# A change to a kernel

A Trainium2 kernel in Tile. Each change is traced through the code before it is run; then its result is given, and at the end why.

## The inputs

From the reference program:

~~~python
D_MODEL = 1024
BATCH = 1
SEQ = 1024
DEPTH = 2
GRID_W = 64
CTX_LEN = 256
N_MOD = 6
EPS = 1e-6
MLA_HEADS = 8
MLA_NOPE = 64
MLA_ROPE = 32
MLA_V = 64
MLA_Q_LORA = 256
MLA_KV_LORA = 128
ROPE_BASE = 10000.0
Q_BLOCK = 128
CONV_CH = 256
CONV_K = 31
HY_CH = 256
HY_ORDER = 2
HY_SHORT_K = 3
HY_EMB = 33
HY_BANDS = 16
HY_HID = 64
HY_DECAY_SLOW = 3.07
HY_DECAY_FAST = 15.35
MLA_OUT = MLA_HEADS * MLA_V
MIX_WIDTH = MLA_OUT + CONV_CH + HY_CH
OFF_KV = MLA_Q_LORA
OFF_CONV = OFF_KV + MLA_KV_LORA + MLA_ROPE
OFF_HY = OFF_CONV + 2 * CONV_CH
IN_COLS = OFF_HY + (HY_ORDER + 1) * HY_CH
N_EXPERTS = 16
EXPERT_FF = 1024
CAPACITY_FACTOR = 2
kernel_name = 'hybrid_mla_conformer_hyena_ec_block'
~~~

The reference program's inputs, by name, type and shape:

~~~text
x: float32 [1, 1024, 1024]
c: float32 [1, 1024]
ctx: float32 [1, 256, 1024]
c_ctx: float32 [1024]
mod_w: float32 [2, 1024, 6144]
mod_b: float32 [2, 6144]
norm1_g: float32 [2, 1024]
w_in: float32 [2, 1024, 1696]
q_a_g: float32 [2, 256]
w_q_b: float32 [2, 256, 768]
kv_a_g: float32 [2, 128]
w_kv_b: float32 [2, 128, 1024]
conv_dw_w: float32 [2, 31, 256]
conv_dw_b: float32 [2, 256]
conv_ln_g: float32 [2, 256]
conv_ln_b: float32 [2, 256]
hy_short_w: float32 [2, 3, 768]
hy_short_b: float32 [2, 768]
hy_w1: float32 [2, 33, 64]
hy_b1: float32 [2, 64]
hy_w2: float32 [2, 64, 64]
hy_b2: float32 [2, 64]
hy_w3: float32 [2, 64, 1024]
hy_sin_freq: float32 [2, 2, 64]
hy_decay: float32 [2, 256]
hy_skip: float32 [2, 2, 256]
group_norm_g: float32 [2, 1024]
w_out: float32 [2, 1024, 1024]
norm2_g: float32 [2, 1024]
router_w: float32 [2, 1024, 16]
w_gate: float32 [2, 16, 1024, 1024]
w_up: float32 [2, 16, 1024, 1024]
w_down: float32 [2, 16, 1024, 1024]
final_norm_g: float32 [1024]
~~~

## The kernel

This version passes the check below. Parts that the changes do not touch are left out, as marked.

~~~python
import math
from contextlib import ExitStack
import numpy as np
import concourse.bass as bass
import concourse.tile as tile
from concourse import bacc as _bacc
from concourse import mybir
from concourse.bass_utils import run_bass_kernel_spmd as _run
from concourse.masks import make_identity
F32 = mybir.dt.float32
F32R = mybir.dt.float32r
U32 = mybir.dt.uint32
AF = mybir.ActivationFunctionType
ALU = mybir.AluOpType
AX = mybir.AxisListType
EPS = 1e-6
ATT_SCALE = 96.0 ** -0.5
PADW = 15 + 1024 + 15 + 256 + 15
def _bc(ap, n):
    return bass.AP(tensor=ap.tensor, offset=ap.offset, ap=[[0, n]] + [list(x) for x in ap.ap])
class Kernel:
    def __init__(self, nc, tc, A, out, es, dbg=None):
        self.nc, self.tc, self.A, self.out, self.dbg = nc, tc, A, out, dbg or {}
        self.T, self.S, self.V, self.G = nc.tensor, nc.scalar, nc.vector, nc.gpsimd
        self.pp = None
        self.dp = es.enter_context(tc.tile_pool(name="dram", bufs=1, space=bass.MemoryType.DRAM))
        self.cp = es.enter_context(tc.tile_pool(name="const", bufs=1))
        self.n = 0
    def pool(self, es, name, bufs=2):
        return es.enter_context(self.tc.tile_pool(name=name, bufs=bufs, reuse_waits="tile"))
    def banks(self, es, **tags):
        assert sum(tags.values()) <= 8
        self.n += 1
        pool = es.enter_context(self.tc.tile_pool(name=f"psum{self.n}", bufs=1, space=bass.MemoryType.PSUM, reuse_waits="tile"))
        def ps(tag, shape=(128, 512)):
            self.n += 1
            return pool.tile(list(shape), F32, name=f"{tag}{self.n}", tag=tag, bufs=tags[tag])
        return ps
    def t(self, pool, shape, dt, tag, bufs=None):
        self.n += 1
        return pool.tile(list(shape), dt, name=f"{tag}_{self.n}", tag=tag, bufs=bufs)
    def dump(self, name, ap):
        if name in self.dbg:
            self.nc.sync.dma_start(self.dbg[name], ap)
    def hilo(self, hi, lo, src):
        self.S.activation(hi, src, AF.Copy)
        self.V.tensor_tensor(lo, src, hi.bitcast(F32), ALU.subtract)
    def mm3(self, out, ah, al, bh, bl, first, last):
        mm = self.T.matmul
        mm(out, ah, bh, start=first, stop=False, skip_group_check=True)
        mm(out, ah, bl, start=False, stop=False, skip_group_check=True)
        mm(out, al, bh, start=False, stop=last, skip_group_check=True)
    def mm(self, out, a, b, first=True, last=True):
        self.T.matmul(out, a, b, start=first, stop=last, skip_group_check=True)
    def rsqrt(self, out, ss):
        n = out.shape[-1]
        self.G.tensor_scalar(out, ss, EPS, None, ALU.add)
        self.G.tensor_tensor(out, out, self.mhalf[: out.shape[0], :n], ALU.pow)
    def consts(self):
        nc, A, cp = self.nc, self.A, self.cp
# ... lines 61 to 64 left out
        self.ones = self.t(cp, [128, 32], F32, "ones")
# ... lines 66 to 80 left out
        self.yd = [self.t(d, [8, 128, 1280], F32, f"yd{l}") for l in range(2)]
        self.xd = [self.t(d, [1280 - 256 * l, 1024], F32, f"xd{l}") for l in range(2)]
        self.hd = [self.t(d, [1280 - 256 * l, 1024], F32, f"hd{l}") for l in range(2)]
    def mod(self, l):
        nc, A = self.nc, self.A
        with ExitStack() as es:
            P = self.pool(es, f"mod{l}", 2)
            ps = self.banks(es, acc=4, row=2)
            for v in range(6):
                acc = [ps("acc") for _ in range(2)]
# ... lines 91 to 114 left out
    def sin(self, P, out, x, n):
        V = self.V
        k = self.t(P, [64, n], F32, "sk")
        MAGIC = 12582912.0
        V.tensor_scalar(k, x, 1.0 / (2 * math.pi), MAGIC, ALU.mult, ALU.add)
        V.tensor_scalar(k, k, -MAGIC, None, ALU.add)
        c1 = 6.28125
        c2 = float(_r12(np.float64(2 * math.pi - c1)))
        c3 = 2 * math.pi - c1 - c2
        V.scalar_tensor_tensor(x, k, -c1, x, ALU.mult, ALU.add)
        V.scalar_tensor_tensor(x, k, -c2, x, ALU.mult, ALU.add)
        V.scalar_tensor_tensor(x, k, -c3, x, ALU.mult, ALU.add)
        V.tensor_scalar(x, x, 3.1415925, -3.1415925, ALU.min, ALU.max)
        self.S.activation(out, x, AF.Sin)
    def filters(self, l):
        nc, A, S, V, G = self.nc, self.A, self.S, self.V, self.G
        nts = 10 if l == 0 else 8
        npos = 128 * nts
        with ExitStack() as es:
            P = self.pool(es, f"filt{l}", 1)
# ... lines 135 to 155 left out
            for k in range(2):
                K = 33 if k == 0 else 64
# ... lines 158 to 191 left out
            def spectra(lo_t, nk, gdst, units, mats, nrmp, n):
# ... lines 193 to 224 left out
                for u, (nm, ex, m, kind, unit) in enumerate(units):
                    W = self.t(P, [128, 2, nk, 128], F32R, "fw", bufs=3)
# ... lines 227 to 266 left out
    def win(self, l, M):
        nc, A, S, V, G = self.nc, self.A, self.S, self.V, self.G
        last = l == 1
        with ExitStack() as es:
            H = self.pool(es, f"hT{l}", 1)
# ... lines 272 to 276 left out
            with ExitStack() as es2:
                P = self.pool(es2, f"qkv{l}", 2)
# ... lines 279 to 289 left out
                for g0, g1 in ((0, 4), (4, 8), (8, 10)):
                    ctx = g0 == 8
                    N = 128 * (g1 - g0)
                    xs = []
                    for i in range(g0, g1):
# ... lines 295 to 305 left out
                        V.tensor_scalar(x, x, r, None, ALU.mult)
                        xs.append(x)
                    a, b = (2, 3) if ctx else (0, 1)
                    for k in range(8):
                        p = ps("t")
                        for i, x in enumerate(xs):
                            self.T.transpose(p[:, 128 * i:128 * i + 128], x.rearrange("p (f k) -> p k f", k=8)[:, k, :], self.ident)
                        sl = slice(128 * g0, 128 * g0 + N)
                        v = self.t(P, [128, 512], F32, "hv", bufs=3)
                        S.activation(hh[:, k, sl], p[:, :N], AF.Identity, bias=cols[:, b, k:k + 1], scale=cols[:, a, k:k + 1])
                        V.tensor_scalar(v[:, :N], p[:, :N], cols[:, a, k:k + 1], cols[:, b, k:k + 1], ALU.mult, ALU.add)
                        V.tensor_tensor(hl[:, k, sl], v[:, :N], hh[:, k, sl].bitcast(F32), ALU.subtract)
                    noq = ctx and last
                    c0 = 256 if noq else 0
                    tq = [None if noq and f < 2 else ps("q") for f in range(4)]
                    for i in range(g0, g1):
                        p = ps("mm")
                        for k in range(8):
                            self.mm3(p[:, c0:448], hh[:, k, 128 * i:128 * i + 128], hl[:, k, 128 * i:128 * i + 128],
                                     wh[:, k, c0:448], wl[:, k, c0:448], k == 0, k == 7)
                        st = self.t(P, [128, 2], F32, "st2", bufs=4)
                        r = self.t(P, [128, 2], F32, "rst2", bufs=4)
                        jk = self.t(P, [128, 256], F32, "junk2")
                        u = self.t(P, [128, 448], F32, "uqkv")
                        if not noq:
                            S.activation(jk, p[:, 0:256], AF.Square, scale=1.0 / 16, accum_out=st[:, 0:1])
                        S.activation(jk[:, 0:128], p[:, 256:384], AF.Square, scale=128.0 ** -0.5, accum_out=st[:, 1:2])
                        self.rsqrt(r[:, int(noq):2], st[:, int(noq):2])
                        if not noq:
                            S.activation(u[:, 0:256], p[:, 0:256], AF.Copy, scale=r[:, 0:1])
                        S.activation(u[:, 256:384], p[:, 256:384], AF.Copy, scale=r[:, 1:2])
                        if ctx:
                            V.tensor_copy(u[:, 384:416], p[:, 384:416])
# ... lines 339 to 343 left out
                        for f in range(4):
                            if tq[f] is None:
                                continue
                            w = 128 if f < 3 else 32
                            self.T.transpose(tq[f][0:w, 128 * j:128 * j + 128], u[:, 128 * f:128 * f + w], self.ident)
                    for f in range(3):
                        if tq[f] is None:
                            continue
                        dh, dl = (M["qh"][:, f, sl], M["ql"][:, f, sl]) if f < 2 else (M["kvh"][:, sl], M["kvl"][:, sl])
                        S.activation(dh, tq[f][:, :N], AF.Copy, scale=gq[:, f:f + 1])
                        V.scalar_tensor_tensor(dl, tq[f][:, :N], gq[:, f:f + 1], dh.bitcast(F32), ALU.mult, ALU.subtract)
                    self.hilo(M["krh"][64:96, sl], M["krl"][64:96, sl], tq[3][0:32, :N])
            with ExitStack() as es2:
                P = self.pool(es2, f"wfm{l}", 2)
                ps = self.banks(es2, mm=8)
                sc = self.t(P, [128, 6, 4], F32, "scols", bufs=1)
                nc.sync.dma_start(sc, A["hy_short"][l])
                pad = M["pad"]
                V.memset(pad, 0.0)
                chunks = [(0, 512), (512, 512)] + ([] if last else [(1024, 256)])
                th = None
                for m in range(10):
                    wr = self.t(P, [128, 8, 128], F32, "wfr")
                    nc.sync.dma_start(wr, A["w_fm"][l][m])
                    wh = self.t(P, [128, 8, 128], F32R, "wfh")
                    wl = self.t(P, [128, 8, 128], F32R, "wfl")
                    self.hilo(wh, wl, wr)
                    pss = []
                    for c, N in chunks:
                        p = ps("mm")
                        for k in range(8):
                            self.mm3(p[:, :N], wh[:, k, :], wl[:, k, :], hh[:, k, c:c + N], hl[:, k, c:c + N], k == 0, k == 7)
                        pss.append(p)
                    if m in (0, 2):
                        th = self.t(P, [128, 1280], F32, "th")
                        for (c, N), p in zip(chunks, pss):
                            S.activation(th[:, c:c + N], p[:, :N], AF.Tanh, scale=0.5)
                    elif m in (1, 3):
                        for (c, N), p in zip(chunks, pss):
                            o = 15 + c if c < 1024 else 30 + c
                            V.scalar_tensor_tensor(pad[:, m // 2, o:o + N], th[:, c:c + N], 1.0, p[:, :N], ALU.add, ALU.mult)
                    else:
                        h = m - 4
# ... lines 387 to 399 left out
    def conv(self, l, M, P, ps):
        nc, A, S, V, G = self.nc, self.A, self.S, self.V, self.G
        last = l == 1
        nt = 8 if last else 10
        n = 1024 if last else 1024 + 15 + 256
        w = self.t(P, [128, 2, 35], F32, "cw", bufs=1)
        nc.sync.dma_start(w, A["conv_cols"][l])
        w2 = self.t(P, [128, 2, 35], F32, "cw2", bufs=1)
        V.tensor_scalar(w2, w, 0.5, None, ALU.mult)
        pad = M["pad"]
        acc = []
        for ct in range(2):
            a = self.t(P, [128, 1295], F32, f"cacc{ct}", bufs=1)
            V.tensor_scalar(a[:, :n], pad[:, ct, 0:n], w2[:, ct, 0:1], w[:, ct, 31:32], ALU.mult, ALU.add)
            for k in range(1, 31):
                V.scalar_tensor_tensor(a[:, :n], pad[:, ct, k:k + n], w2[:, ct, k:k + 1], a[:, :n], ALU.mult, ALU.add)
            acc.append(a)
        for i in range(nt):
            o = 128 * i if i < 8 else 1039 + 128 * (i - 8)
            p = ps("p")
            for ct in range(2):
                self.T.transpose(p[:, 128 * ct:128 * ct + 128], acc[ct][:, o:o + 128], self.ident)
            bs = self.t(P, [128, 6], F32, "bs")
            mv = self.t(P, [128, 2], F32, "mv")
            r = self.t(P, [128, 1], F32, "cr")
            V.bn_stats(bs, p[:, 0:256])
            V.bn_aggr(mv, bs)
            self.rsqrt(r, mv[:, 1:2])
            xh = self.t(P, [128, 256], F32, "cxh")
            V.tensor_scalar(xh, p[:, 0:256], mv[:, 0:1], r, ALU.subtract, ALU.mult)
            pb = ps("p", (128, 2, 128))
            zz = self.t(P, [128, 2, 128], F32, "czz")
            for ct in range(2):
                self.T.transpose(pb[:, ct, :], xh[:, 128 * ct:128 * ct + 128], self.ident)
            for ct in range(2):
                S.activation(zz[:, ct, :], pb[:, ct, :], AF.Identity, bias=w2[:, ct, 33:34], scale=w2[:, ct, 32:33])
            th = self.t(P, [128, 2, 128], F32, "cth")
            y = self.t(P, [128, 2, 128], F32, "cy")
            S.activation(th, zz, AF.Tanh)
            V.scalar_tensor_tensor(y, th, 1.0, zz, ALU.add, ALU.mult)
            nc.sync.dma_start(self.yd[l][4:6, :, 128 * i:128 * i + 128].rearrange("c p t -> p c t"), y)
    def mla(self, l, M):
        nc, A, S, V, G = self.nc, self.A, self.S, self.V, self.G
        last = l == 1
        with ExitStack() as es:
            P = self.pool(es, f"mla{l}", 2)
            C = self.pool(es, f"conv{l}", 2)
            ps = self.banks(es, s=3, o=2, den=1, p=2)
            tab = self.t(P, [128, 1280], F32, "tab", bufs=1)
            nc.sync.dma_start(tab, A["k_tab"])
            seld = self.t(P, [128, 2, 128], F32, "seld", bufs=1)
            nc.sync.dma_start(seld, A["k_seld"])
            K, Q, QC = [], [], []
            for s in range(2):
                kh = self.t(P, [128, 1280], F32R, f"Kh{s}", bufs=1)
                kl = self.t(P, [128, 1280], F32R, f"Kl{s}", bufs=1)
                V.memset(kh[96:128, :].bitcast(F32), 1.0)
                V.memset(kl[96:128, :].bitcast(F32), 0.0)
                S.activation(kh[64:96, :], M["krh"][64:96, :].bitcast(F32), AF.Copy)
                S.activation(kl[64:96, :], M["krl"][64:96, :].bitcast(F32), AF.Copy)
                K.append((kh, kl))
                qh = self.t(P, [128, 1024], F32R, f"Qh{s}", bufs=1)
                ql = self.t(P, [128, 1024], F32R, f"Ql{s}", bufs=1)
                V.memset(ql[96:128, :].bitcast(F32), 0.0)
                Q.append((qh, ql))
                if not last:
                    qh = self.t(P, [128, 256], F32R, f"QCh{s}", bufs=1)
                    ql = self.t(P, [128, 256], F32R, f"QCl{s}", bufs=1)
                    V.memset(ql[96:128, :].bitcast(F32), 0.0)
                    QC.append((qh, ql))
            wr = self.t(P, [128, 512], F32, "wvr", bufs=1)
            nc.sync.dma_start(wr, A["w_v"][l])
            wh = self.t(P, [128, 512], F32R, "wvh", bufs=1)
            wl = self.t(P, [128, 512], F32R, "wvl", bufs=1)
            self.hilo(wh, wl, wr)
            Vt = self.t(P, [128, 10, 512], F32, "Vt", bufs=1)
            for i in range(10):
                p = ps("p")
                s = slice(128 * i, 128 * i + 128)
                self.mm3(p, M["kvh"][:, s], M["kvl"][:, s], wh, wl, True, True)
                S.activation(Vt[:, i, :], p, AF.Copy)
            for hp in range(4):
                wr = self.t(P, [128, 128], F32, "wkr")
                nc.sync.dma_start(wr, A["w_k"][l][hp])
                wh = self.t(P, [128, 128], F32R, "wkh")
                wl = self.t(P, [128, 128], F32R, "wkl")
                self.hilo(wh, wl, wr)
                for c, N in ((0, 512), (512, 512), (1024, 256)):
                    p = ps("p")
                    s = slice(c, c + N)
                    self.mm3(p[:, :N], wh, wl, M["kvh"][:, s], M["kvl"][:, s], True, True)
                    for j in range(2):
                        self.hilo(K[j][0][0:64, s], K[j][1][0:64, s], p[64 * j:64 * j + 64, :N])
                for j in range(2):
                    hd = 2 * hp + j
                    wr = self.t(P, [128, 2, 128], F32, "wqr")
                    nc.sync.dma_start(wr, A["w_q"][l][hd])
                    wh = self.t(P, [128, 2, 128], F32R, "wqh")
                    wl = self.t(P, [128, 2, 128], F32R, "wql")
                    self.hilo(wh, wl, wr)
                    for c, N in ((0, 512), (512, 512), (1024, 256))[: 2 if last else 3]:
                        p = ps("p")
                        s = slice(c, c + N)
                        for k in range(2):
                            self.mm3(p[:, :N], wh[:, k, :], wl[:, k, :], M["qh"][:, k, s], M["ql"][:, k, s], k == 0, k == 1)
                        tq = self.t(P, [96, 512], F32, "tq")
                        dh, dl = (Q[j][0][0:96, s], Q[j][1][0:96, s]) if c < 1024 else (QC[j][0][0:96, :], QC[j][1][0:96, :])
                        if c < 1024:
                            t2 = self.t(P, [96, 512], F32, "tq2")
                            V.tensor_tensor(tq, p[0:96, :], tab[0:96, s], ALU.mult)
                            V.tensor_tensor(t2[64:96, :], p[96:128, :], tab[96:128, s], ALU.mult)
                            G.tensor_tensor(tq[64:96, :], tq[64:96, :], t2[64:96, :], ALU.add)
                            self.hilo(dh, dl, tq)
                        else:
                            self.hilo(dh, dl, p[0:96, :N])
                self.attend(P, ps, l, hp, K, Q, Vt, seld, 1024, range(10), 0)
                if not last:
                    self.attend(P, ps, l, hp, K, QC, Vt, seld, 256, range(8, 10), 1024)
            self.conv(l, M, C, ps)
        self.dump(f"yd{l}", self.yd[l])
    def attend(self, P, ps, l, hp, K, Q, Vt, seld, nq, kts, base):
        nc, A, S, V, G = self.nc, self.A, self.S, self.V, self.G
        k0, nk = 128 * kts[0], 128 * len(kts)
        qt = nq // 128
        kch = [(c, min(512, k0 + nk - c)) for c in range(k0, k0 + nk, 512)]
        qch = [(c, min(512, nq - c)) for c in range(0, nq, 512)]
        for j in range(2):
            mx = self.t(P, [128, 8, 3], F32, "mx")
            for q in range(qt):
                for n, (c, N) in enumerate(kch):
                    p = ps("p")
                    self.mm(p[:, :N], Q[j][0][0:96, 128 * q:128 * q + 128], K[j][0][0:96, c:c + N])
                    V.tensor_reduce(mx[:, q, n:n + 1], p[:, :N], AX.X, ALU.max)
            mz = self.t(P, [128, 8, 32], F32, "mz")
            V.memset(mz, 0.0)
            m1 = self.t(P, [128, 8], F32, "m1")
            V.tensor_reduce(m1[:, :qt], mx[:, :qt, :len(kch)], AX.X, ALU.max)
            V.tensor_scalar(mz[:, :qt, 0], m1[:, :qt], -1.0, None, ALU.mult)
            for c, N in qch:
                p = ps("p")
                for q in range(c // 128, (c + N) // 128):
                    self.T.transpose(p[0:32, 128 * q - c:128 * q - c + 128], mz[:, q, :], self.ident)
                S.activation(Q[j][0][96:128, c:c + N], p[0:32, :N], AF.Copy)
        oacc = [ps("o") for _ in qch]
        den = ps("den")
        nq2 = len(qch)
        for kt in kts:
            pts = []
            for ci, (c, N) in enumerate(qch):
                for j in range(2):
                    p = ps("s")
                    s = slice(128 * kt, 128 * kt + 128)
                    self.mm3(p[:, :N], K[j][0][:, s], K[j][1][:, s], Q[j][0][:, c:c + N], Q[j][1][:, c:c + N], True, True)
                    pt = self.t(P, [128, 512], F32, "pt", bufs=8)
                    S.activation(pt[:, :N], p[:, :N], AF.Exp, scale=ATT_SCALE)
                    pts.append((ci, j, N, pt))
            f, e = kt == kts[0], kt == kts[-1]
            for ci, j, N, pt in pts:
                hd = 2 * hp + j
                self.mm(oacc[ci][64 * j:64 * j + 64, :N], Vt[:, kt, 64 * hd:64 * hd + 64], pt[:, :N], f, e)
            if (kt - kts[0]) % 2 == 0:
                prev = pts
                continue
            for (ci, j, N, pt), (_, _, _, pv) in zip(pts, prev):
                r = 32 * (nq2 * j + ci)
                sm = self.t(P, [128, 512], F32, "psum", bufs=4)
                G.tensor_tensor(sm[:, :N], pv[:, :N], pt[:, :N], ALU.add)
                self.mm(den[r:r + 32, :N], self.ones, sm[:, :N], kt == kts[1], e)
        rows = 64 * nq2
        N = qch[0][1]
        rd = self.t(P, [128, 512], F32, "rd")
        V.reciprocal(rd[:rows, :N], den[:rows, :N])
        for ci, (c, N) in enumerate(qch):
            p = ps("p")
            sd = seld[:rows, ci, :] if nq2 == 2 else self.seldc[:rows, :]
            self.mm(p[:, :N], sd, rd[:rows, :N])
            bc = self.t(P, [128, 512], F32, "bc")
            S.activation(bc[:, :N], p[:, :N], AF.Copy)
            o = self.t(P, [128, 512], F32, "ao")
            V.tensor_tensor(o[:, :N], oacc[ci][:, :N], bc[:, :N], ALU.mult)
            nc.sync.dma_start(self.yd[l][hp][:, base + c:base + c + N], o[:, :N])
    def hyena(self, l):
        nc, A, S, V, G = self.nc, self.A, self.S, self.V, self.G
        last = l == 1
        n = 1024 if last else 1280
        with ExitStack() as es:
            P = self.pool(es, f"hy{l}", 2)
            ps = self.banks(es, t=2, x=2, acc=4)
            D = {}
            for nm, k, m in (("C45", 4, 512), ("S45", 4, 512), ("C2", 2, 256), ("C4", 2, 256), ("S2", 2, 256), ("S4", 2, 256),
                             ("C2i", 2, 256), ("S2i", 2, 256)):
                d = self.t(P, [128, 2, k, m], F32R, f"d{nm}", bufs=1)
                G.dma_start(d, A[f"k_{nm}"])
                D[nm] = d
            if not last:
                dc = self.t(P, [128, 2, 6, 128], F32R, "dctx", bufs=1)
                G.dma_start(dc, A["k_dctx"])
# ... lines 597 to 599 left out
            def transposed(src, nb, tag):
                hi = self.t(P, [128, nb, 256], F32R, tag + "h", bufs=1)
                lo = self.t(P, [128, nb, 256], F32R, tag + "l", bufs=1)
                for b in range(0, nb, 2):
                    w = min(2, nb - b)
                    p = ps("t", (128, 2, 256))
                    for t in range(w):
                        for ct in range(2):
                            self.T.transpose(p[:, t, 128 * ct:128 * ct + 128], src[ct][:, 128 * (b + t):128 * (b + t) + 128], self.ident)
                    self.hilo(hi[:, b:b + w, :], lo[:, b:b + w, :], p[:, :w, :])
                return hi, lo
            def product(px, gt):
                x = px.rearrange("p (s c) -> p s c", s=2)
                m1 = self.t(P, [128, 2, 256], F32, "m1y")
                m2 = self.t(P, [128, 2, 256], F32, "m2y")
                V.tensor_tensor(m1, x, gt[:, 0:2, :], ALU.mult)
                V.tensor_tensor(m2, x[:, ::-1, :], gt[:, 2:4, :], ALU.mult)
                G.tensor_tensor(m1, m1, m2, ALU.add)
                yh = self.t(P, [128, 2, 256], F32R, "yh")
                yl = self.t(P, [128, 2, 256], F32R, "yl")
                self.hilo(yh, yl, m1)
                return yh, yl
            y = [z[:, 0, :], z[:, 1, :]]
            for o in range(2):
                sg = {"e": [], "o": [], "ee": [], "eo": [], "oe": [], "oo": []}
                for ct in range(2):
                    f = {}
                    for nm, src, h in (("e", None, 512), ("o", None, 512), ("ee", "e", 256), ("eo", "e", 256), ("oe", "o", 256), ("oo", "o", 256)):
                        s = y[ct] if src is None else f[src]
                        d = self.t(P, [128, h], F32, "f" + nm)
                        V.tensor_tensor(d, s[:, 0:h], s[:, 2 * h - 1:h - 1:-1], ALU.add if nm[-1] == "e" else ALU.subtract)
                        f[nm] = d
                        sg[nm].append(d)
                dt = {nm: transposed(sg[nm], 4 if len(nm) == 1 else 2, "t" + nm) for nm in ("ee", "oo", "eo", "oe", "o", "e")}
                def forward(p, s, Dm, j, data, nb):
                    for b in range(nb):
                        self.mm3(p[:, 256 * s:256 * s + 256], Dm[:, 0, b, 128 * j:128 * j + 128], Dm[:, 1, b, 128 * j:128 * j + 128],
                                 data[0][:, b, :], data[1][:, b, :], b == 0, b == nb - 1)
                def load_g(u, gd):
                    g = self.t(P, [128, 4, 256], F32, "gt", bufs=3)
                    nc.sync.dma_start(g, gd[u, o])
                    return g
                pe = [ps("acc") for _ in range(2)]
                oe = [ps("acc") for _ in range(2)]
# ... lines 644 to 655 left out
                EO = []
# ... lines 657 to 669 left out
                pP = [ps("acc") for _ in range(2)]
                pQ = [ps("acc") for _ in range(2)]
# ... lines 672 to 703 left out
                    pq = [ps("acc") for _ in range(2)]
# ... lines 705 to 727 left out
    def wout(self, l, R):
        nc, A, S, V, G = self.nc, self.A, self.S, self.V, self.G
        last = l == 1
        nt = 8 if last else 10
        with ExitStack() as es:
            P = self.pool(es, f"wo{l}", 2)
# ... lines 734 to 831 left out
        nc, A, S, V, G = self.nc, self.A, self.S, self.V, self.G
# ... lines 833 to 869 left out
    def moe(self, l, R):
        nc, A, S, V, G = self.nc, self.A, self.S, self.V, self.G
        last = l == 1
        with ExitStack() as es:
            P = self.pool(es, f"moe{l}", 2)
# ... lines 875 to 885 left out
            E = [dict() for _ in range(16)]
# ... lines 887 to 920 left out
            def tokens(e):
# ... lines 922 to 930 left out
                if not last:
# ... lines 932 to 935 left out
                    S.activation(d["xc"].rearrange("p a b -> p (a b)"), p[:, 0:256], AF.Copy)
            def weights(nm, e, kh):
                w = self.t(P, [128, 4, 1024], F32, "raw", bufs=4)
                nc.sync.dma_start(w, A[nm][l, e].rearrange("(p k) n -> p k n", k=8)[:, 4 * kh:4 * kh + 4, :])
                return w
            def product(w, kh, x, accs):
                for q in range(2):
                    wh = self.t(P, [128, 2, 1024], F32R, "mwh", bufs=3)
                    wl = self.t(P, [128, 2, 1024], F32R, "mwl", bufs=3)
                    for kk in range(2):
                        self.hilo(wh[:, kk], wl[:, kk], w[:, 2 * q + kk, :])
                    for kk in range(2):
                        k = 4 * kh + 2 * q + kk
                        for c in range(2):
                            d = slice(512 * c, 512 * c + 512)
                            self.mm3(accs[c], x[0][:, k, :], x[1][:, k, :], wh[:, kk, d], wl[:, kk, d], k == 0, k == 7)
            def up(e, kh):
                d = E[e]
                if kh == 0:
                    d["acc"] = [[ps("acc") for _ in range(2)] for _ in range(2)]
                d["raw"] = []
                for m, nm in enumerate(("w_gate", "w_up")):
                    w = weights(nm, e, kh)
                    d["raw"].append(w)
                    product(w, kh, d["x"], d["acc"][m])
            def up_ctx(e, kh):
                d = E[e]
                if kh == 0:
                    d["pc"] = ps("cx")
                for kk in range(4):
                    k = 4 * kh + kk
                    for m in range(2):
                        for c in range(2):
                            r = 32 * (2 * m + c)
                            self.mm(d["pc"][r:r + 32, :], d["xc"][:, k, :], d["raw"][m][:, kk, 512 * c:512 * c + 512], k == 0, k == 7)
# ... lines 971 to 977 left out
                    V.tensor_tensor(h[:, s], sg, d["acc"][1][c], ALU.mult)
# ... lines 979 to 1031 left out
            for e in range(17):
                if e < 16:
                    if e < 15:
                        fetch(e + 1)
                    up(e, 0)
                    if not last:
                        up_ctx(e, 0)
                if e > 0:
                    hidden(e - 1)
                    if not last:
                        hidden_ctx(e - 1)
                    down(e - 1)
                if e < 16:
                    up(e, 1)
                    if not last:
                        up_ctx(e, 1)
                    if e < 15:
                        tokens(e + 1)
        self.dump(f"xo{l}", self.xd[l])
    def final(self):
        nc, A, S, V, G = self.nc, self.A, self.S, self.V, self.G
        with ExitStack() as es:
            P = self.pool(es, "fin", 3)
# ... lines 1055 to 1067 left out
    def run(self, stop=None):
# ... lines 1069 to 1072 left out
        for l in range(2):
            self.mod(l)
            self.filters(l)
            with ExitStack() as es:
                MP = self.pool(es, f"mix{l}", 1)
                M = {"qh": self.t(MP, [128, 2, 1280], F32R, "qh"), "ql": self.t(MP, [128, 2, 1280], F32R, "ql"),
                     "kvh": self.t(MP, [128, 1280], F32R, "kvh"), "kvl": self.t(MP, [128, 1280], F32R, "kvl"),
                     "krh": self.t(MP, [128, 1280], F32R, "krh"), "krl": self.t(MP, [128, 1280], F32R, "krl"),
                     "pad": self.t(MP, [128, 2, PADW], F32, "pad")}
                self.win(l, M)
                if stop == f"win{l}":
                    return
                self.mla(l, M)
                if stop == f"mla{l}":
# ... lines 1087 to 1090 left out
            with ExitStack() as es:
                RP = self.pool(es, f"rt{l}", 1)
                R = {"lg": self.t(RP, [128, 10, 16], F32, "lg"), "aff": self.t(RP, [128, 10, 16], F32, "aff"),
# ... lines 1094 to 1102 left out
def _r12(a):
    m, e = np.frexp(a)
    return np.ldexp(np.rint(np.ldexp(m, 12)), e - 12).astype(np.float32)
def _parts(a):
    hi = _r12(a)
    lo = _r12(a - hi.astype(np.float64))
    return hi, lo
def _mat(a):
    t, f = a.shape
    return np.stack([p.reshape(t // 128, 128, f).transpose(1, 0, 2) for p in _parts(a)], axis=1).copy()
def _constants():
    pi = np.pi
    k = {}
    ii = np.arange
    s2 = np.zeros((128, 2), np.float32)
    s16 = np.zeros((128, 16), np.float32)
    for r in range(128):
        if r % 32 < 2:
# ... lines 1121 to 1123 left out
    k["k_sel2"], k["k_sel16"] = s2, s16
    sd = np.zeros((128, 2, 128), np.float32)
    sdc = np.zeros((128, 128), np.float32)
    for j in range(2):
        for c in range(2):
# ... lines 1129 to 1131 left out
    k["k_iota"] = np.tile(ii(1, 129, dtype=np.float32), (128, 1))
    k["k_tid"] = ii(1280, dtype=np.float32).reshape(10, 128).T.copy()
    k["k_half"] = np.repeat(ii(2, dtype=np.float32), 32)[:, None].copy()
    row, col = np.repeat(ii(16, dtype=np.float32), 64), np.tile(ii(64, dtype=np.float32), 16)
    inv = np.float32(10000.0) ** (-ii(0, 16, 2, dtype=np.float32) / np.float32(16))
    ang = np.stack([row[:, None] * inv, col[:, None] * inv], axis=1).astype(np.float32)
    cos, sin = np.cos(ang), np.sin(ang)
    cr = np.stack([cos, cos], axis=2).reshape(1024, 32)
    sr = np.stack([-sin, sin], axis=2).reshape(1024, 32)
    tab = np.zeros((128, 1280), np.float32)
    tab[0:96] = 1
    tab[64:96, :1024] = cr.T
    tab[96:128, :1024] = sr.T
    k["k_tab"] = tab
    k["k_ropek"] = np.stack([x.reshape(8, 128, 32).transpose(1, 0, 2) for x in (cr, sr)], axis=1).copy()
    zs, ts = [], []
    for n in (1024, 256):
        f32 = np.float32
        t = np.linspace(0.0, 1.0, n, dtype=f32)
        w = (f32(2.0 * math.pi) * ii(n, dtype=f32) / f32(n)).astype(f32)
# ... lines 1152 to 1155 left out
        pos = np.concatenate([a, np.where(a == 0, n // 2, n - a)])
        zs.append(z[pos].T)
        ts.append(-t[pos].reshape(n // 128, 128).T)
    k["k_zT"] = np.concatenate(zs, axis=1).copy()
    k["k_tneg"] = np.concatenate(ts, axis=1).copy()
    def filt(n, blocks, k2):
# ... lines 1162 to 1167 left out
        for kk in even + odd + [k2]:
            outs.append(cosm(kk))
        for kk in even:
            outs.append(sinm(kk))
        for kk in odd:
            m = sinm(kk)
            m[0] = -np.where(((kk - 1) // 2) % 2 == 0, 1.0, -1.0)
            outs.append(m)
        return np.stack([_mat(m) for m in outs])
    even = [4 * ii(128), 4 * (128 + ii(128)), 4 * ii(128) + 2, 4 * (128 + ii(128)) + 2]
# ... lines 1178 to 1184 left out
    k["k_filtc"] = filt(256, (even, odd), k2)
    er = np.zeros((2, 3, 128), np.float32)
    er[0, 0], er[0, 1], er[0, 2] = 1, -1, 1
    er[1, 0] = er[1, 2] = np.where(ii(128) % 2 == 0, 1, -1)
    er[1, 2, 0] = 1
    k["k_er"] = er
    def dct(h):
        t, m = ii(h)[:, None], ii(h)[None]
        c4 = np.cos(pi * (((2 * t + 1) * (2 * m + 1)) % (8 * h)) / (4 * h))
        s4 = np.sin(pi * (((2 * t + 1) * (2 * m + 1)) % (8 * h)) / (4 * h))
        c2 = np.cos(pi * (((2 * t + 1) * m) % (4 * h)) / (2 * h))
        mm = np.where(m == 0, h, m)
        s2 = np.sin(pi * (((2 * t + 1) * mm) % (4 * h)) / (2 * h))
        c2i, s2i = c2.T.copy(), s2.T.copy()
        c2i[0] *= 0.5
        s2i[0] *= 0.5
        return c4, s4, c2, s2, c2i, s2i
# ... lines 1202 to 1204 left out
    for nm, m in (("C4", c4), ("S4", s4), ("C2", c2), ("S2", s2), ("C2i", c2i), ("S2i", s2i)):
# ... lines 1206 to 1209 left out
_SWAP = np.concatenate([np.concatenate([ii + 8 + np.arange(8), ii + np.arange(8)]) for ii in (0, 16)])
def arrays(**I):
    I = {k: np.ascontiguousarray(np.asarray(v)) for k, v in I.items()}
    L = 2
# ... lines 1214 to 1219 left out
    kr = 384
# ... lines 1221 to 1242 left out
def kernel(**inputs):
    a = arrays(**inputs)
    nc = _bacc.Bacc("TRN2", target_bir_lowering=False, num_devices=1)
    A = {n: nc.dram_tensor(f"in_{n}_dram", v.shape, mybir.dt.from_np(v.dtype), kind="ExternalInput").ap()
         for n, v in a.items()}
    out = nc.dram_tensor("out_0_dram", (1, 1024, 1024), F32, kind="ExternalOutput").ap()
    with tile.TileContext(nc) as tc, ExitStack() as es:
        Kernel(nc, tc, A, out.rearrange("b t f -> (b t) f"), es).run()
    r = _run(nc, [{f"in_{n}_dram": v for n, v in a.items()}], core_ids=[0])
    return r.results[0]["out_0_dram"]
~~~

## The check

Each version is built for the chip and then run in the instruction-level simulator with its race detector on. The run must end, and the outputs must be finite and agree with the reference within bounds. A version can fail by a data race, a semaphore race, a deadlock, NaN or inf, wrong values, a read of memory that it has not written, or a refusal by the build. The simulator fills memory that was never written with NaN and refuses most reads of bytes that still belong to an earlier tile. Tile gives a tile its slot at its first write; tiles of one tag take their slots in the order in which the code first writes them, while other ready work may be reordered; a deadlock over slots is found when the kernel is built.

## Change 1, to the kernel above

~~~diff
--- before.py
+++ after.py
@@ -352,7 +352,8 @@
                         dh, dl = (M["qh"][:, f, sl], M["ql"][:, f, sl]) if f < 2 else (M["kvh"][:, sl], M["kvl"][:, sl])
                         S.activation(dh, tq[f][:, :N], AF.Copy, scale=gq[:, f:f + 1])
                         V.scalar_tensor_tensor(dl, tq[f][:, :N], gq[:, f:f + 1], dh.bitcast(F32), ALU.mult, ALU.subtract)
-                    self.hilo(M["krh"][64:96, sl], M["krl"][64:96, sl], tq[3][0:32, :N])
+                    S.activation(M["kr"][64:96, sl], tq[3][0:32, :N], AF.Copy)
+                    V.tensor_tensor(M["kr"][96:128, sl], tq[3][0:32, :N], M["kr"][64:96, sl].bitcast(F32), ALU.subtract)
             with ExitStack() as es2:
                 P = self.pool(es2, f"wfm{l}", 2)
                 ps = self.banks(es2, mm=8)
@@ -407,13 +408,15 @@
         w2 = self.t(P, [128, 2, 35], F32, "cw2", bufs=1)
         V.tensor_scalar(w2, w, 0.5, None, ALU.mult)
         pad = M["pad"]
-        acc = []
+        acc = [self.t(P, [128, 1295], F32, f"cacc{ct}", bufs=1) for ct in range(2)]
         for ct in range(2):
-            a = self.t(P, [128, 1295], F32, f"cacc{ct}", bufs=1)
-            V.tensor_scalar(a[:, :n], pad[:, ct, 0:n], w2[:, ct, 0:1], w[:, ct, 31:32], ALU.mult, ALU.add)
-            for k in range(1, 31):
-                V.scalar_tensor_tensor(a[:, :n], pad[:, ct, k:k + n], w2[:, ct, k:k + 1], a[:, :n], ALU.mult, ALU.add)
-            acc.append(a)
+            a = acc[ct]
+            for k in range(31):
+                if k == 0:
+                    V.tensor_scalar(a[:, :n], pad[:, ct, 0:n], w2[:, ct, 0:1], w[:, ct, 31:32], ALU.mult, ALU.add)
+                else:
+                    V.scalar_tensor_tensor(a[:, :n], pad[:, ct, k:k + n], w2[:, ct, k:k + 1], a[:, :n], ALU.mult, ALU.add)
+                yield
         for i in range(nt):
             o = 128 * i if i < 8 else 1039 + 128 * (i - 8)
             p = ps("p")
@@ -425,7 +428,7 @@
             V.bn_stats(bs, p[:, 0:256])
             V.bn_aggr(mv, bs)
             self.rsqrt(r, mv[:, 1:2])
-            xh = self.t(P, [128, 256], F32, "cxh")
+            xh = self.t(P, [128, 256], F32, "cxh", bufs=1)
             V.tensor_scalar(xh, p[:, 0:256], mv[:, 0:1], r, ALU.subtract, ALU.mult)
             pb = ps("p", (128, 2, 128))
             zz = self.t(P, [128, 2, 128], F32, "czz")
@@ -433,96 +436,115 @@
                 self.T.transpose(pb[:, ct, :], xh[:, 128 * ct:128 * ct + 128], self.ident)
             for ct in range(2):
                 S.activation(zz[:, ct, :], pb[:, ct, :], AF.Identity, bias=w2[:, ct, 33:34], scale=w2[:, ct, 32:33])
-            th = self.t(P, [128, 2, 128], F32, "cth")
-            y = self.t(P, [128, 2, 128], F32, "cy")
+            th = self.t(P, [128, 2, 128], F32, "cth", bufs=1)
             S.activation(th, zz, AF.Tanh)
-            V.scalar_tensor_tensor(y, th, 1.0, zz, ALU.add, ALU.mult)
-            nc.sync.dma_start(self.yd[l][4:6, :, 128 * i:128 * i + 128].rearrange("c p t -> p c t"), y)
+            V.scalar_tensor_tensor(zz, th, 1.0, zz, ALU.add, ALU.mult)
+            nc.sync.dma_start(self.yd[l][4:6, :, 128 * i:128 * i + 128].rearrange("c p t -> p c t"), zz)
+            yield
     def mla(self, l, M):
         nc, A, S, V, G = self.nc, self.A, self.S, self.V, self.G
         last = l == 1
         with ExitStack() as es:
+            C = self.pool(es, f"conv{l}", 2)
             P = self.pool(es, f"mla{l}", 2)
-            C = self.pool(es, f"conv{l}", 2)
             ps = self.banks(es, s=3, o=2, den=1, p=2)
-            tab = self.t(P, [128, 1280], F32, "tab", bufs=1)
+            tab = self.t(P, [128, 1024], F32, "tab", bufs=1)
             nc.sync.dma_start(tab, A["k_tab"])
             seld = self.t(P, [128, 2, 128], F32, "seld", bufs=1)
             nc.sync.dma_start(seld, A["k_seld"])
-            K, Q, QC = [], [], []
+            D = []
             for s in range(2):
-                kh = self.t(P, [128, 1280], F32R, f"Kh{s}", bufs=1)
-                kl = self.t(P, [128, 1280], F32R, f"Kl{s}", bufs=1)
-                V.memset(kh[96:128, :].bitcast(F32), 1.0)
-                V.memset(kl[96:128, :].bitcast(F32), 0.0)
-                S.activation(kh[64:96, :], M["krh"][64:96, :].bitcast(F32), AF.Copy)
-                S.activation(kl[64:96, :], M["krl"][64:96, :].bitcast(F32), AF.Copy)
-                K.append((kh, kl))
-                qh = self.t(P, [128, 1024], F32R, f"Qh{s}", bufs=1)
-                ql = self.t(P, [128, 1024], F32R, f"Ql{s}", bufs=1)
-                V.memset(ql[96:128, :].bitcast(F32), 0.0)
-                Q.append((qh, ql))
-                if not last:
-                    qh = self.t(P, [128, 256], F32R, f"QCh{s}", bufs=1)
-                    ql = self.t(P, [128, 256], F32R, f"QCl{s}", bufs=1)
-                    V.memset(ql[96:128, :].bitcast(F32), 0.0)
-                    QC.append((qh, ql))
-            wr = self.t(P, [128, 512], F32, "wvr", bufs=1)
+                d = {"K": [], "Q": [], "QC": []}
+                for j in range(2):
+                    kh = self.t(P, [128, 1280], F32R, f"Kh{s}{j}", bufs=1)
+                    kl = self.t(P, [128, 1280], F32R, f"Kl{s}{j}", bufs=1)
+                    G.memset(kh[96:128, :].bitcast(F32), 1.0)
+                    G.memset(kl[96:128, :].bitcast(F32), 0.0)
+                    S.activation(kh[64:96, :], M["kr"][64:96, :].bitcast(F32), AF.Copy)
+                    S.activation(kl[64:96, :], M["kr"][96:128, :].bitcast(F32), AF.Copy)
+                    d["K"].append((kh, kl))
+                    for nm, n in (("Q", 1024), ("QC", 256)):
+                        if nm == "QC" and last:
+                            continue
+                        u = "" if nm == "QC" else s
+                        if nm == "QC" and s == 1:
+                            d["QC"].append(D[0]["QC"][j])
+                            continue
+                        qh = self.t(P, [128, n], F32R, f"{nm}h{u}{j}", bufs=1)
+                        ql = self.t(P, [128, n], F32R, f"{nm}l{u}{j}", bufs=1)
+                        G.memset(ql[96:128, :].bitcast(F32), 0.0)
+                        d[nm].append((qh, ql))
+                D.append(d)
+            Vt = self.t(P, [128, 10, 512], F32, "Vt", bufs=1)
+            wr = self.t(P, [128, 512], F32, "pt", bufs=8)
             nc.sync.dma_start(wr, A["w_v"][l])
-            wh = self.t(P, [128, 512], F32R, "wvh", bufs=1)
-            wl = self.t(P, [128, 512], F32R, "wvl", bufs=1)
+            wh = self.t(P, [128, 512], F32R, "pt", bufs=8)
+            wl = self.t(P, [128, 512], F32R, "pt", bufs=8)
             self.hilo(wh, wl, wr)
-            Vt = self.t(P, [128, 10, 512], F32, "Vt", bufs=1)
+            conv = self.conv(l, M, C, ps)
+            self.prepare(P, ps, l, 0, M, D[0], tab)
             for i in range(10):
                 p = ps("p")
                 s = slice(128 * i, 128 * i + 128)
                 self.mm3(p, M["kvh"][:, s], M["kvl"][:, s], wh, wl, True, True)
                 S.activation(Vt[:, i, :], p, AF.Copy)
             for hp in range(4):
-                wr = self.t(P, [128, 128], F32, "wkr")
-                nc.sync.dma_start(wr, A["w_k"][l][hp])
-                wh = self.t(P, [128, 128], F32R, "wkh")
-                wl = self.t(P, [128, 128], F32R, "wkl")
-                self.hilo(wh, wl, wr)
-                for c, N in ((0, 512), (512, 512), (1024, 256)):
-                    p = ps("p")
-                    s = slice(c, c + N)
-                    self.mm3(p[:, :N], wh, wl, M["kvh"][:, s], M["kvl"][:, s], True, True)
-                    for j in range(2):
-                        self.hilo(K[j][0][0:64, s], K[j][1][0:64, s], p[64 * j:64 * j + 64, :N])
-                for j in range(2):
-                    hd = 2 * hp + j
-                    wr = self.t(P, [128, 2, 128], F32, "wqr")
-                    nc.sync.dma_start(wr, A["w_q"][l][hd])
-                    wh = self.t(P, [128, 2, 128], F32R, "wqh")
-                    wl = self.t(P, [128, 2, 128], F32R, "wql")
-                    self.hilo(wh, wl, wr)
-                    for c, N in ((0, 512), (512, 512), (1024, 256))[: 2 if last else 3]:
-                        p = ps("p")
-                        s = slice(c, c + N)
-                        for k in range(2):
-                            self.mm3(p[:, :N], wh[:, k, :], wl[:, k, :], M["qh"][:, k, s], M["ql"][:, k, s], k == 0, k == 1)
-                        tq = self.t(P, [96, 512], F32, "tq")
-                        dh, dl = (Q[j][0][0:96, s], Q[j][1][0:96, s]) if c < 1024 else (QC[j][0][0:96, :], QC[j][1][0:96, :])
-                        if c < 1024:
-                            t2 = self.t(P, [96, 512], F32, "tq2")
-                            V.tensor_tensor(tq, p[0:96, :], tab[0:96, s], ALU.mult)
-                            V.tensor_tensor(t2[64:96, :], p[96:128, :], tab[96:128, s], ALU.mult)
-                            G.tensor_tensor(tq[64:96, :], tq[64:96, :], t2[64:96, :], ALU.add)
-                            self.hilo(dh, dl, tq)
-                        else:
-                            self.hilo(dh, dl, p[0:96, :N])
-                self.attend(P, ps, l, hp, K, Q, Vt, seld, 1024, range(10), 0)
+                d = D[hp % 2]
                 if not last:
-                    self.attend(P, ps, l, hp, K, QC, Vt, seld, 256, range(8, 10), 1024)
-            self.conv(l, M, C, ps)
+                    self.attend(P, ps, l, hp, d["K"], d["QC"], Vt, seld, 256, range(8, 10), 1024)
+                if hp < 3:
+                    self.prepare(P, ps, l, hp + 1, M, D[(hp + 1) % 2], tab)
+                    for _ in range(21):
+                        next(conv, None)
+                else:
+                    for _ in conv:
+                        pass
+                self.attend(P, ps, l, hp, d["K"], d["Q"], Vt, seld, 1024, range(10), 0)
         self.dump(f"yd{l}", self.yd[l])
-    def attend(self, P, ps, l, hp, K, Q, Vt, seld, nq, kts, base):
+    def prepare(self, P, ps, l, hp, M, d, tab):
         nc, A, S, V, G = self.nc, self.A, self.S, self.V, self.G
-        k0, nk = 128 * kts[0], 128 * len(kts)
+        last = l == 1
+        K, Q, QC = d["K"], d["Q"], d["QC"]
+        wr = self.t(P, [128, 128], F32, "wkr", bufs=1)
+        nc.sync.dma_start(wr, A["w_k"][l][hp])
+        wh = self.t(P, [128, 128], F32R, "wkh")
+        wl = self.t(P, [128, 128], F32R, "wkl")
+        self.hilo(wh, wl, wr)
+        for c, N in ((0, 512), (512, 512), (1024, 256)):
+            p = ps("p")
+            s = slice(c, c + N)
+            self.mm3(p[:, :N], wh, wl, M["kvh"][:, s], M["kvl"][:, s], True, True)
+            for j in range(2):
+                self.hilo(K[j][0][0:64, s], K[j][1][0:64, s], p[64 * j:64 * j + 64, :N])
+        for j in range(2):
+            hd = 2 * hp + j
+            wr = self.t(P, [128, 2, 128], F32, "wqr", bufs=1)
+            nc.sync.dma_start(wr, A["w_q"][l][hd])
+            wh = self.t(P, [128, 2, 128], F32R, "wqh")
+            wl = self.t(P, [128, 2, 128], F32R, "wql")
+            self.hilo(wh, wl, wr)
+            for c, N in ((0, 512), (512, 512), (1024, 256))[: 2 if last else 3]:
+                p = ps("p")
+                s = slice(c, c + N)
+                for k in range(2):
+                    self.mm3(p[:, :N], wh[:, k, :], wl[:, k, :], M["qh"][:, k, s], M["ql"][:, k, s], k == 0, k == 1)
+                dh, dl = (Q[j][0][0:96, s], Q[j][1][0:96, s]) if c < 1024 else (QC[j][0][0:96, :], QC[j][1][0:96, :])
+                if c < 1024:
+                    tq = self.t(P, [96, 512], F32, "tq")
+                    t2 = self.t(P, [96, 512], F32, "tq2", bufs=1)
+                    V.tensor_tensor(tq, p[0:96, :], tab[0:96, s], ALU.mult)
+                    V.tensor_tensor(t2[64:96, :], p[96:128, :], tab[96:128, s], ALU.mult)
+                    G.tensor_tensor(tq[64:96, :], tq[64:96, :], t2[64:96, :], ALU.add)
+                    self.hilo(dh, dl, tq)
+                else:
+                    self.hilo(dh, dl, p[0:96, :N])
+        if not last:
+            self.largest(P, ps, K, QC, 256, 1024, 256)
+        self.largest(P, ps, K, Q, 1024, 0, 1280)
+    def largest(self, P, ps, K, Q, nq, k0, nk):
+        V = self.V
         qt = nq // 128
         kch = [(c, min(512, k0 + nk - c)) for c in range(k0, k0 + nk, 512)]
-        qch = [(c, min(512, nq - c)) for c in range(0, nq, 512)]
         for j in range(2):
             mx = self.t(P, [128, 8, 3], F32, "mx")
             for q in range(qt):
@@ -530,16 +552,20 @@
                     p = ps("p")
                     self.mm(p[:, :N], Q[j][0][0:96, 128 * q:128 * q + 128], K[j][0][0:96, c:c + N])
                     V.tensor_reduce(mx[:, q, n:n + 1], p[:, :N], AX.X, ALU.max)
-            mz = self.t(P, [128, 8, 32], F32, "mz")
+            mz = self.t(P, [128, 8, 32], F32, "mz", bufs=1)
             V.memset(mz, 0.0)
             m1 = self.t(P, [128, 8], F32, "m1")
             V.tensor_reduce(m1[:, :qt], mx[:, :qt, :len(kch)], AX.X, ALU.max)
             V.tensor_scalar(mz[:, :qt, 0], m1[:, :qt], -1.0, None, ALU.mult)
-            for c, N in qch:
+            for c in range(0, nq, 512):
+                N = min(512, nq - c)
                 p = ps("p")
                 for q in range(c // 128, (c + N) // 128):
                     self.T.transpose(p[0:32, 128 * q - c:128 * q - c + 128], mz[:, q, :], self.ident)
-                S.activation(Q[j][0][96:128, c:c + N], p[0:32, :N], AF.Copy)
+                self.S.activation(Q[j][0][96:128, c:c + N], p[0:32, :N], AF.Copy)
+    def attend(self, P, ps, l, hp, K, Q, Vt, seld, nq, kts, base):
+        nc, A, S, V, G = self.nc, self.A, self.S, self.V, self.G
+        qch = [(c, min(512, nq - c)) for c in range(0, nq, 512)]
         oacc = [ps("o") for _ in qch]
         den = ps("den")
         nq2 = len(qch)
@@ -562,20 +588,20 @@
                 continue
             for (ci, j, N, pt), (_, _, _, pv) in zip(pts, prev):
                 r = 32 * (nq2 * j + ci)
-                sm = self.t(P, [128, 512], F32, "psum", bufs=4)
+                sm = self.t(P, [128, 512], F32, "psum", bufs=3)
                 G.tensor_tensor(sm[:, :N], pv[:, :N], pt[:, :N], ALU.add)
                 self.mm(den[r:r + 32, :N], self.ones, sm[:, :N], kt == kts[1], e)
         rows = 64 * nq2
         N = qch[0][1]
-        rd = self.t(P, [128, 512], F32, "rd")
+        rd = self.t(P, [128, 512], F32, "rd", bufs=1)
         V.reciprocal(rd[:rows, :N], den[:rows, :N])
         for ci, (c, N) in enumerate(qch):
             p = ps("p")
             sd = seld[:rows, ci, :] if nq2 == 2 else self.seldc[:rows, :]
             self.mm(p[:, :N], sd, rd[:rows, :N])
-            bc = self.t(P, [128, 512], F32, "bc")
+            bc = self.t(P, [128, 512], F32, "bc", bufs=1)
             S.activation(bc[:, :N], p[:, :N], AF.Copy)
-            o = self.t(P, [128, 512], F32, "ao")
+            o = self.t(P, [128, 512], F32, "ao", bufs=1)
             V.tensor_tensor(o[:, :N], oacc[ci][:, :N], bc[:, :N], ALU.mult)
             nc.sync.dma_start(self.yd[l][hp][:, base + c:base + c + N], o[:, :N])
     def hyena(self, l):
@@ -1077,7 +1103,7 @@
                 MP = self.pool(es, f"mix{l}", 1)
                 M = {"qh": self.t(MP, [128, 2, 1280], F32R, "qh"), "ql": self.t(MP, [128, 2, 1280], F32R, "ql"),
                      "kvh": self.t(MP, [128, 1280], F32R, "kvh"), "kvl": self.t(MP, [128, 1280], F32R, "kvl"),
-                     "krh": self.t(MP, [128, 1280], F32R, "krh"), "krl": self.t(MP, [128, 1280], F32R, "krl"),
+                     "kr": self.t(MP, [128, 1280], F32R, "kr"),
                      "pad": self.t(MP, [128, 2, PADW], F32, "pad")}
                 self.win(l, M)
                 if stop == f"win{l}":
@@ -1138,10 +1164,9 @@
     cos, sin = np.cos(ang), np.sin(ang)
     cr = np.stack([cos, cos], axis=2).reshape(1024, 32)
     sr = np.stack([-sin, sin], axis=2).reshape(1024, 32)
-    tab = np.zeros((128, 1280), np.float32)
-    tab[0:96] = 1
-    tab[64:96, :1024] = cr.T
-    tab[96:128, :1024] = sr.T
+    tab = np.ones((128, 1024), np.float32)
+    tab[64:96] = cr.T
+    tab[96:128] = sr.T
     k["k_tab"] = tab
     k["k_ropek"] = np.stack([x.reshape(8, 128, 32).transpose(1, 0, 2) for x in (cr, sr)], axis=1).copy()
     zs, ts = [], []
~~~

### Trace

1. Hunks in order.
- `win`: `krh`/`krl` become one tile `kr`, hi in rows 64:96 and lo in rows 96:128.
- `conv`: becomes a generator. Both `cacc` tiles are made up front, with one yield per tap and one per output tile. `cxh` and `cth` go to one buffer, and `cy` is dropped, with `zz` updated in place and stored.
- `mla`: pool `C` opens before `P`; `tab` is 1024 wide; there are two sets of K and Q, one shared QC set, and memsets on `G`; the `w_v` tiles use tag `pt`; the order of work changes.
- `prepare` and `largest` are split out of the old loop and `attend`; `mz`, `wkr`, `wqr`, `tq2`, `rd`, `bc`, `ao` get one buffer, `psum` three.
- `run`: allocates `kr`. `_constants`: `k_tab` is [128,1024].

2. `kr`: is every byte written before it is read, and is the new operand legal? The ScalarE copy writes rows 64:96 at `sl`. The VectorE op `V.tensor_tensor(M["kr"][96:128, sl], tq[3][0:32, :N], M["kr"][64:96, sl].bitcast(F32), ALU.subtract)` reads one PSUM and one SBUF tensor and writes 32 partitions starting at 96. The Trainium skill's PSUM page allows one PSUM tensor input per VectorE instruction. The hang condition on its VectorE page needs two SBUF inputs in different quadrants, and here there is one. The groups (0,4), (4,8), (8,10) cover columns 0..1279. In the last layer's context group, `tq[3]` still exists, because only f<2 becomes None. Both halves are complete for both layers.

3. Consumers: `kl[64:96, :]` is copied from `M["kr"][96:128, :]`, 32 partitions from quadrant 3 to quadrant 2, and `kh` from rows 64:96. Hi and lo land where the old code put them. No printed line still uses `krh` or `krl`; the left-out parts of `win` cannot be checked.

4. `tab`: `np.ones((128, 1024))` with rows 64:96 = cos and 96:128 = sin. `tab[0:96, s]` is read only under `c < 1024`, so s ends at 1024. The context branch never touched it. Shapes agree with the DMA into [128,1024].

5. Generator `conv`: does all of it run, before pool `C` closes? Taps yield 2*31 = 62 times. For hp 0, 1, 2, 21 calls each make 63: 62 taps plus output tile i=0. At hp=3 `for _ in conv` drains the remaining 9 (layer 0) or 7 (layer 1). First trip: `w`, `w2` and tap ct=0,k=0, the `tensor_scalar` with bias. Call 31 is ct=0,k=30; call 32 is ct=1,k=0, writing `acc[1]`. Indices: k=30 reads `pad[:, ct, 30:30+1295]`, ending at 1325 = PADW. The last tile reads 1167:1295 of 1295. `cacc0` and `cacc1` are separate tags, so nothing is lost between yields.

6. `zz` in place: `scalar_tensor_tensor(zz, th, 1.0, zz)` reads and writes the same elements in one stream, both inputs [128,...] starting at partition 0. The DMA then reads `zz`; with two `czz` buffers, tile i+2 waits for that DMA, which Tile tracks as an accessor. The value (tanh(z)+1)*z matches the old `y`.

7. Double sets: does `prepare(hp+1)` overwrite something `attend(hp)` still needs? hp=0 uses D[0] and prepares D[1]; hp=1 uses D[1] and prepares D[0], whose last reader, the 1024-query attend of hp=0, was emitted earlier. QC is shared: `d["QC"].append(D[0]["QC"][j])`. The context attend of hp is emitted before `prepare(hp+1)`, which rewrites QC rows 0:96 and, through `largest`, row block 96:128. So each context attend sees its own head pair, and the write-after-read is tracked on one tile. At hp=3 nothing is prepared. `D[0]` is in the list by s=1, and with `last` both branches skip QC.

8. Unwritten rows: Q hi rows 96:128 come from `largest` (columns 0:512, 512:1024; QC 0:256), Q lo rows 96:128 from `G.memset` for all four Q pairs and both QC pairs. K rows 0:64 come from `prepare`, 64:96 from the copies, 96:128 from memsets to 1 and 0. Rows 64:128 persist per set and are never rewritten. `largest` runs after K and Q are written; its chunks for 1280 are 512, 512, 256, three columns of `mx`; for QC one chunk at 1024. GpSimd memsets touch SBUF only, so the ban on PSUM is respected.

9. Slots. Tag `pt`, 8 slots: `wr`, `wh`, `wl` take three, and their last readers (`hilo` for `wr`, the `Vt` matmuls for `wh` and `wl`) are emitted before any attend. The 1024 attend keeps 4 `pts` plus 4 `prev` = 8; the next even kt needs slots freed by the previous pair, whose readers all precede it. `psum` with three: the fourth `sm` waits on the first `den` matmul, earlier in the PE stream. `bc`, `ao`, `rd`, `mz`, `tq2`, `wkr`, `wqr`, `cxh`, `cth` each reach their last reader before the next write of their tag. PSUM: 3+2+1+2 = 8 banks. In `conv`, `p` ends at `xh` and `pb` at `zz`, inside one step. Tag `o`: context takes one, then two, with readers emitted in between. No cycle in program order.

10. Space grows by a second K/Q set, so bytes per partition at layer 0.
- mix: 2*10240 + 3*5120 + 10600 = 46,440.
- conv: cw/cw2 about 576, cacc 2*5184 = 10,368, small about 192, cxh 1024, czz 2048, cth 1024: 15,232.
- mla: tab 4096, seld 1024, K 8*5120 = 40,960, Q 8*4096 = 32,768, QC 4096, Vt 20,480, pt 16,384, wk 2560, wq 5120, tq 4096, tq2 2048, mx 192, mz 1024, m1 64, psum 6144, rd/bc/ao 6144: 147,200.

Sum about 208,900. The Trainium skill's SBUF page gives 224 - 16 KiB, about 208 KiB usable, leaving about 3,900 for `const`. Its printed members are `ones` at 128 bytes, plus `ident` (512 if 128 wide), `seldc` (512) and `mhalf`; lines 61 to 64 and 66 to 80 are left out, so the sum cannot be closed. A `k_iota` tile and selectors would add under 1 KiB, which would fit; a 2 KiB `ropek` there would make it close.

11. dtype sharing of `pt` (F32 and F32R) is 4 bytes for both, and `hilo` writes the F32R tiles as before, so the rounding source is unchanged.

12. Weighing: values, slots and initialisation all close. The riskiest new access is the shared QC, closed by the context attend being emitted ahead of `prepare(hp+1)`. The remaining risk is a build refusal for space, with roughly 4 KiB left for constants that are partly unseen. The forecast is a pass.

Verdict before the run: it passes the check (chance of passing: 82 in 100).

### Result

The version passed the check.

## Why change 1 passed

A near version produced NaN or inf:

~~~text
NonfiniteError: dt.float32@s745_3595_set:[[512, 128], [1, 256]]_acted has 2 nonfinite elements, 0.006103515625%
~~~

From that version to this one:

~~~diff
--- before.py
+++ after.py
@@ -490,4 +490,7 @@
                 S.activation(Vt[:, i, :], p, AF.Copy)
             for hp in range(4):
+                d = D[hp % 2]
+                if not last:
+                    self.attend(P, ps, l, hp, d["K"], d["QC"], Vt, seld, 256, range(8, 10), 1024)
                 if hp < 3:
                     self.prepare(P, ps, l, hp + 1, M, D[(hp + 1) % 2], tab)
@@ -497,7 +500,4 @@
                     for _ in conv:
                         pass
-                d = D[hp % 2]
-                if not last:
-                    self.attend(P, ps, l, hp, d["K"], d["QC"], Vt, seld, 256, range(8, 10), 1024)
                 self.attend(P, ps, l, hp, d["K"], d["Q"], Vt, seld, 1024, range(10), 0)
         self.dump(f"yd{l}", self.yd[l])
~~~

The riskiest place is the context query pair, which both sets share: `d["QC"].append(D[0]["QC"][j])`. `prepare(hp+1)` rewrites QC rows 0:96 with the next head pair's queries, and `largest` rewrites rows 96:128 with that pair's negated maxima. The version holds because `self.attend(P, ps, l, hp, d["K"], d["QC"], ...)` now stands before `self.prepare(P, ps, l, hp + 1, ...)`, so each context attend is traced against its own pair, and Tile orders the later overwrite behind those reads.

In the near version the same call stood after `prepare`. For hp 0, 1 and 2 in layer 0 the keys of pair hp then met queries and maxima of pair hp+1. Tile kept that order faithfully; the order itself was wrong. The subtracted maximum no longer bounded the scores, so `AF.Exp` could overflow.

The message fits: 128 rows of stride 512 with 256 columns is the shape of `pt[:, :N]` with N=256, and 2 of 32,768 elements is 0.0061 %. It does not name the instruction, but `s745` is a tile of tag `s`, which in this kernel only the Exp activation reads; `bc` has the same shape, but is copied from a tile of tag `p`. The two versions differ only in where these lines stand. The rule comes from the code: a buffer used by two iterations must be read before the next iteration's writer is traced.

On a chip. No chip run of this version is shown, and a pass in the simulator leaves that open.

The trace in hindsight. Step 7 decided it: it found the shared QC and closed it with the context attend being emitted "before `prepare(hp+1)`", which is exactly what the near version reverses. Recounted: 62 tap yields plus output tile 0 make 63 calls, leaving 9 or 7; 46,440 + 15,232 + 147,200 = 208,872 bytes, about 3,900 below the limit of about 212,800. Step 10 could not close its sum because `const` is partly left out, and its "would add under 1 KiB" was a guess; the build's success settles that doubt. Step 3 left open whether unseen lines of `win` use the old names; the run settles that as well.

To carry over. When a change prepares the next iteration ahead of the current one and double-buffers most tiles, list the tiles still shared by both sets and check that each one's current reader is written before the call that refills it.
